# Seven-product gate matmuls widened to a fourth chunk pair, with the sum preparation rescheduled and the per-layer bias load reordered on GpSimd

A Trainium2 kernel in raw Bass, reviewed for correctness before it was run.

## The reference

~~~python
import math
import jax, jax.numpy as jnp
from jax import lax
import numpy as np
D_MODEL = 2048
BATCH = 1
SEQ = 256
DEPTH = 2
CHUNK = 64
A_HEADS = 8
A_HEAD_DIM = 128
IDX_HEADS = 16
IDX_DIM = 64
TOPK_MAX = 256
Q_BLOCK = 128
B_HEADS = 16
B_KV_HEADS = 2
B_HEAD_DIM = 64
WINDOW = 128
WIN_CHUNKS = WINDOW // CHUNK
D_FF = 4 * D_MODEL
N_BUCKETS = 32
MAX_DISTANCE = 128
EPS = 1e-6
A_WIDTH = A_HEADS * A_HEAD_DIM
B_WIDTH = B_HEADS * B_HEAD_DIM
B_KV_WIDTH = B_KV_HEADS * B_HEAD_DIM
IN_SPLITS = (A_WIDTH, A_WIDTH, A_WIDTH, IDX_HEADS * IDX_DIM, IDX_DIM, IDX_HEADS, B_WIDTH, B_KV_WIDTH, B_KV_WIDTH)
IN_WIDTH = sum(IN_SPLITS)
kernel_name = "hybrid_dsa_swa_gated_trunk"
def rmsnorm(x, g):
    xf = x.astype(jnp.float32)
    y = xf * lax.rsqrt(jnp.mean(xf * xf, axis=-1, keepdims=True) + EPS)
    return (y * g.astype(jnp.float32)).astype(x.dtype)
def t5_bucket(rel):
    half = N_BUCKETS // 2
    n = -rel
    ret = jnp.where(n < 0, half, 0)
    n = jnp.abs(n)
    max_exact = half // 2
    nf = jnp.maximum(n, 1).astype(jnp.float32)
    large = max_exact + (jnp.log(nf / max_exact) / math.log(MAX_DISTANCE / max_exact) * (half - max_exact)).astype(jnp.int32)
    large = jnp.minimum(large, half - 1)
    return ret + jnp.where(n < max_exact, n, large)
def dsa_branch(qa, ka, va, q_idx, k_idx, w_idx, bias_tab):
    bsz, seq = qa.shape[0], qa.shape[1]
    topk = min(TOPK_MAX, seq // 4)
    nb = seq // Q_BLOCK
    key_chunk = jnp.arange(seq, dtype=jnp.int32) // CHUNK
    def to_blocks(a):
        return jnp.swapaxes(a.reshape((bsz, nb, Q_BLOCK) + a.shape[2:]), 0, 1)
    starts = jnp.arange(nb, dtype=jnp.int32) * Q_BLOCK
    def block(args):
        q_b, qi_b, wi_b, start = args
        q_pos = start + jnp.arange(Q_BLOCK, dtype=jnp.int32)
        q_chunk = q_pos // CHUNK
        s_idx = jnp.einsum('bqhd,bsd->bqhs', qi_b, k_idx).astype(jnp.float32) * (IDX_DIM ** -0.5)
        w = wi_b.astype(jnp.float32) * (IDX_HEADS ** -0.5)
        score = jnp.einsum('bqh,bqhs->bqs', w, jax.nn.relu(s_idx))
        admissible = key_chunk[None, :] <= q_chunk[:, None]
        score = jnp.where(admissible[None], score, -jnp.inf)
        _, sel = lax.top_k(score, topk)
        k_sel = jax.vmap(lambda kb, ib: kb[ib])(ka, sel)
        v_sel = jax.vmap(lambda vb, ib: vb[ib])(va, sel)
        logits = jnp.einsum('bqhd,bqkhd->bhqk', q_b, k_sel).astype(jnp.float32) * (A_HEAD_DIM ** -0.5)
        rel = sel - q_pos[None, :, None]
        bias = bias_tab.astype(jnp.float32)[t5_bucket(rel)]
        logits = logits + jnp.transpose(bias, (0, 3, 1, 2))
        valid = (sel // CHUNK) <= q_chunk[None, :, None]
        logits = jnp.where(valid[:, None], logits, -jnp.inf)
        p = jax.nn.softmax(logits, axis=-1).astype(v_sel.dtype)
        return jnp.einsum('bhqk,bqkhd->bqhd', p, v_sel)
    out = lax.map(block, (to_blocks(qa), to_blocks(q_idx), to_blocks(w_idx), starts))
    return jnp.swapaxes(out, 0, 1).reshape(bsz, seq, A_WIDTH)
def swa_branch(qb, kb, vb, sinks, bias_tab):
    bsz, seq = qb.shape[0], qb.shape[1]
    nc = seq // CHUNK
    group = B_HEADS // B_KV_HEADS
    win = WIN_CHUNKS * CHUNK
    q = qb.reshape(bsz, nc, CHUNK, B_KV_HEADS, group, B_HEAD_DIM)
    def band(a):
        a = a.reshape(bsz, nc, CHUNK, B_KV_HEADS, B_HEAD_DIM)
        parts = []
        for w in range(WIN_CHUNKS - 1, -1, -1):
            parts.append(jnp.pad(a, ((0, 0), (w, 0), (0, 0), (0, 0), (0, 0)))[:, :nc])
        return jnp.concatenate(parts, axis=2)
    k = band(kb)
    v = band(vb)
    logits = jnp.einsum('bcqkgd,bcskd->bckgqs', q, k).astype(jnp.float32) * (B_HEAD_DIM ** -0.5)
    q_off = jnp.arange(CHUNK, dtype=jnp.int32)
    k_off = jnp.arange(win, dtype=jnp.int32) - (WIN_CHUNKS - 1) * CHUNK
    rel = k_off[None, :] - q_off[:, None]
    bias = bias_tab.astype(jnp.float32)[t5_bucket(rel)]
    bias = jnp.transpose(bias, (2, 0, 1)).reshape(B_KV_HEADS, group, CHUNK, win)
    logits = logits + bias[None, None]
    key_chunk = jnp.arange(nc, dtype=jnp.int32)[:, None] - (WIN_CHUNKS - 1) + jnp.arange(win, dtype=jnp.int32)[None, :] // CHUNK
    valid = key_chunk >= 0
    logits = jnp.where(valid[None, :, None, None, None, :], logits, -jnp.inf)
    sink = sinks.astype(jnp.float32).reshape(B_KV_HEADS, group)[None, None, :, :, None, None]
    m = jnp.maximum(jnp.max(logits, axis=-1, keepdims=True), sink)
    p = jnp.exp(logits - m)
    denom = jnp.sum(p, axis=-1, keepdims=True) + jnp.exp(sink - m)
    p = (p / denom).astype(v.dtype)
    o = jnp.einsum('bckgqs,bcskd->bcqkgd', p, v)
    return o.reshape(bsz, seq, B_WIDTH)
def setup_inputs(seed: int = 0) -> dict:
    key = jax.random.key(seed)
    ks = jax.random.split(key, 13)
    f32 = jnp.float32
    def w(k, shape, fan_in):
        return jax.random.normal(k, shape, f32) * (fan_in ** -0.5)
    return {
        "x": jax.random.normal(ks[0], (BATCH, SEQ, D_MODEL), f32),
        "w_in": w(ks[1], (DEPTH, D_MODEL, IN_WIDTH), D_MODEL),
        "w_gate": w(ks[2], (DEPTH, D_MODEL, 2 * D_MODEL), D_MODEL),
        "w_branch_a": w(ks[3], (DEPTH, A_WIDTH, D_MODEL), A_WIDTH),
        "w_branch_b": w(ks[4], (DEPTH, B_WIDTH, D_MODEL), B_WIDTH),
        "w_out": w(ks[5], (DEPTH, D_MODEL, D_MODEL), D_MODEL),
        "w_up": w(ks[6], (DEPTH, D_MODEL, D_FF), D_MODEL),
        "w_down": w(ks[7], (DEPTH, D_FF, D_MODEL), D_FF),
        "norm_mix": 1.0 + 0.02 * jax.random.normal(ks[8], (DEPTH, D_MODEL), f32),
        "norm_mlp": 1.0 + 0.02 * jax.random.normal(ks[9], (DEPTH, D_MODEL), f32),
        "sinks": 0.5 * jax.random.normal(ks[10], (DEPTH, B_HEADS), f32),
        "rel_bias": 0.1 * jax.random.normal(ks[11], (N_BUCKETS, A_HEADS + B_HEADS), f32),
        "final_norm": 1.0 + 0.02 * jax.random.normal(ks[12], (D_MODEL,), f32),
    }
def reference(x, w_in, w_gate, w_branch_a, w_branch_b, w_out, w_up, w_down, norm_mix, norm_mlp, sinks, rel_bias, final_norm):
    bsz, seq = x.shape[0], x.shape[1]
    offsets = [int(o) for o in np.cumsum(IN_SPLITS)[:-1]]
    bias_a = rel_bias[:, :A_HEADS]
    bias_b = rel_bias[:, A_HEADS:]
    for l in range(DEPTH):
        h = rmsnorm(x, norm_mix[l])
        proj = h @ w_in[l]
        qa, ka, va, qi, ki, wi, qb, kb, vb = jnp.split(proj, offsets, axis=-1)
        o_a = dsa_branch(
            qa.reshape(bsz, seq, A_HEADS, A_HEAD_DIM),
            ka.reshape(bsz, seq, A_HEADS, A_HEAD_DIM),
            va.reshape(bsz, seq, A_HEADS, A_HEAD_DIM),
            qi.reshape(bsz, seq, IDX_HEADS, IDX_DIM),
            ki, wi, bias_a)
        o_b = swa_branch(
            qb.reshape(bsz, seq, B_HEADS, B_HEAD_DIM),
            kb.reshape(bsz, seq, B_KV_HEADS, B_HEAD_DIM),
            vb.reshape(bsz, seq, B_KV_HEADS, B_HEAD_DIM),
            sinks[l], bias_b)
        gates = jax.nn.sigmoid(h @ w_gate[l])
        g_a, g_b = jnp.split(gates, 2, axis=-1)
        merged = g_a * (o_a @ w_branch_a[l]) + g_b * (o_b @ w_branch_b[l])
        x = x + merged @ w_out[l]
        h = rmsnorm(x, norm_mlp[l])
        x = x + jnp.square(jax.nn.relu(h @ w_up[l])) @ w_down[l]
    return rmsnorm(x, final_norm)
_drawn_inputs = setup_inputs
def setup_inputs(seed=0):
    import zlib
    import numpy as np
    out = dict(_drawn_inputs(seed))
    spreads = {}
    factors = {'sinks': 8.0, 'rel_bias': 3.303, 'final_norm': 2.921}
    for name, (base, spread) in spreads.items():
        noise = np.random.default_rng([zlib.crc32(name.encode()), seed]).standard_normal(out[name].shape)
        drawn = base * np.exp(spread * noise) if base else spread * noise
        out[name] = __import__('jax').numpy.asarray(drawn.astype(out[name].dtype))
    for name, factor in factors.items():
        out[name] = (out[name] * factor).astype(out[name].dtype)
    return out
~~~

## The kernel before

This version passed the check below.

Parts that the change does not touch are left out, as marked.

~~~python
from contextlib import ExitStack
import concourse.bass as bass
from concourse import mybir
ALU = mybir.AluOpType
ACT = mybir.ActivationFunctionType
AX = mybir.AxisListType
F32 = mybir.dt.float32
F32R = mybir.dt.float32r
BF16 = mybir.dt.bfloat16
P = 128
D = 2048
SEQ = 256
DEPTH = 2
TT = SEQ // P
KT = D // P
NB = 512
NBLK = D // NB
D_FF = 4 * D
GROUPS = D_FF // D
CHUNK = 64
A_HEADS, A_DIM = 8, 128
I_HEADS, I_DIM = 16, 64
B_HEADS, B_DIM, B_KV = 16, 64, 2
TOPK = SEQ // 4
N_BUCKETS = 32
EPS = 1e-6
MISC = I_DIM + I_HEADS + 2 * B_KV * B_DIM
O_KI, O_WI, O_KB, O_VB = 0, I_DIM, I_DIM + I_HEADS, I_DIM + I_HEADS + B_KV * B_DIM
REL = 384
SKEW = P * (REL + 1)
BIG = 1e30
OUTSIDE = -3.0e38
TAKEN = -3.4e38
RAW = 4
SLOTS = 4
WINDOW_KEYS = 192
CW = 2 * NB
C_MISC, N_MISC = 0, 8
C_WIN, N_WIN = 8, 10
C_MIXA = C_WIN + 8 * N_WIN
C_MIXB = C_MIXA + 12 * NBLK
C_OUT = C_MIXB + 12 * NBLK
C_MLP = C_OUT + 8 * NBLK
CHUNKS = C_MLP + GROUPS * 64
MAIN = CHUNKS - N_MISC
assert CHUNKS % RAW == 0 and C_OUT % RAW == 0 and C_MLP % RAW == 0
ACT_UNITS = N_WIN + 2 * NBLK + GROUPS * NBLK
DVE_UNITS = 2 * NBLK + NBLK + GROUPS * NBLK
PIECES = NB // P
QUARTERS = P // 32
E_MISC, E_QK, E_QB, E_M, E_XO, E_U, E_XD = 0, 1, 7, 9, 13, 17, 33
MOVES = 36
E_LAST = E_XD - 1
POOL_MOVES = E_LAST - E_U
TAKES = MOVES - E_M
LANDED = 16 * QUARTERS
X3_TURNS, T_FIRST = 2, 8
ROWS = A_HEADS + B_HEADS
COPIES = 8
BIAS_PIECES = P // COPIES
WARM = 256
JOBS = 16
IDX_AT, IDX_STEP, IDX_ROUNDS = C_WIN + 24, 2, 6
TOPK_AT = C_WIN + 40
A_AT, A_STEP = C_WIN + 56, 2
B_AT, B_STEP = C_MIXA + 4, 4
AHEAD = SLOTS
HALF = NB // 2
WIDE_UP = ((1, 3, 5), (), (1, 3, 5, 7), ())
WIDE = ((1, 3, 5), (1, 3, 5, 7), (1, 3, 5, 7), (1, 3, 5, 7))
AT_UP2, AT_UP0, AT_DOWN = 0, len(WIDE_UP[2]), len(WIDE_UP[2]) + len(WIDE_UP[0])
WIDE_AT = tuple(AT_DOWN + sum(len(w) for w in WIDE[:n]) for n in range(NBLK))
N_WIDE = AT_DOWN + sum(len(w) for w in WIDE)
WIDE_GATE = (1, 3, 5)
GATES_WIDE = NBLK * len(WIDE_GATE)
G_SUMS = len(WIDE_GATE)
LAYER_WIDE = GATES_WIDE + (GROUPS - 1) * N_WIDE + len(WIDE_UP[2])
LAYER_SIDES = NBLK + 2 * (GROUPS - 1) + 1
U_SUMS = (GROUPS - 1) * NBLK
SHARED = ((0, 1, 2, 3, 4, 5, 8, 9), (-2, -1, 2, 3, 4, 5, 6, 7))
H_SUMS = 4
B11, B22, B21, T1, T3, T2, T4 = range(7)
S1, S2, S3, S4 = range(4)
class Chain:
    def __init__(self, engine, semaphore):
        self.engine, self.semaphore, self.count = engine, semaphore, 0
    def link(self, instruction):
        self.count += 1
        instruction.then_inc(self.semaphore, 1)
        self.engine.wait_ge(self.semaphore, self.count)
def trunk_kernel(nc, x, w_misc, w_main, gains, sinks, rel_bias, onehot, final_gain, bias_rows, out):
    with ExitStack() as ctx:
        def sb(name, shape, dt=F32):
            return ctx.enter_context(nc.sbuf_tensor(name, shape, dt))
        def psum(name):
            return ctx.enter_context(nc.psum_tensor(name, [P, NB], F32))
        def sem(name):
            return ctx.enter_context(nc.semaphore(name))
        xs = sb("xs", [P, TT, D])
        h_hl = sb("h_hl", [P, 2, KT, SEQ], F32R)
        o_hl = sb("o_hl", [P, 2, KT, SEQ], F32R)
        qk = sb("qk", [P, 2, A_HEADS, SEQ])
        mixed_a = qk[:].rearrange("p a h s -> p (a h s)").rearrange("p (t d) -> p t d", t=TT)
        with nc.sbuf_tensor("qiv", [P, 8 * SEQ], F32) as qiv, nc.sbuf_tensor("qbT", [P, 8, SEQ], F32) as qbT:
            pass
        m_hl = sb("m_hl", [P, 2, KT // 2, SEQ], F32R)
        qiT = qiv[:, :].rearrange("p (j s) -> p j s", j=8)
        va = qiv[:, :].rearrange("p (t d) -> p t d", t=TT)
        with nc.sbuf_tensor("raw1_room", [P, CW], F32), nc.sbuf_tensor("kiT_kbT", [P, 2, SEQ], F32) as kiT_kbT, \
                nc.sbuf_tensor("ki2", [P, TT, 2, I_DIM], F32) as ki2, nc.sbuf_tensor("pen", [P, 3 * P], BF16) as pen, \
                nc.sbuf_tensor("best8", [P, TOPK // 8, 8], F32) as best8:
            pass
        raw1 = sb("raw1", [P, 2 * CW])
        with nc.sbuf_tensor("raw3_room", [P, CW], F32), nc.sbuf_tensor("misc", [P, TT, MISC], F32) as misc, \
                nc.sbuf_tensor("score", [P, 3 * P], F32) as score:
            pass
        raw3 = sb("raw3", [P, CW + TT * MISC + 3 * P])
        with nc.sbuf_tensor("w_hi3_room", [P, CW], F32), nc.sbuf_tensor("probs0", [P, 3 * P], F32) as probs0, \
                nc.sbuf_tensor("probs1", [P, 3 * P], F32) as probs1:
            pass
        w_hi3 = sb("w_hi3", [P, 7 * HALF], F32R)
        with nc.sbuf_tensor("w_lo3_room", [P, CW], F32), nc.sbuf_tensor("probsT0", [P, 3 * P], F32) as probsT0, \
                nc.sbuf_tensor("probsT1", [P, 3 * P], F32) as probsT1:
            pass
        w_lo3 = sb("w_lo3", [P, 7 * HALF], F32R)
        spread = sb("spread", [P, QUARTERS, PIECES, TT, 32])
        moved = sb("moved", [P, QUARTERS * PIECES * TT * 32])
        scratch = nc.dram_tensor("scratch", (P, NB * TT), F32, kind="Internal")
        bias_a = sb("bias_a", [P, A_HEADS, SEQ])
        with nc.sbuf_tensor("bias_b", [P, B_HEADS, WINDOW_KEYS], F32) as bias_b:
            pass
        s_hh = sb("s_hh", [P, 2, H_SUMS, 4 * P], F32R)
        stage = sb("stage", [P, TT, NB])
        stage2 = sb("stage2", [P, TT, NB])
        raw = [sb("raw0", [P, CW]), raw1, sb("raw2", [P, CW]), raw3]
        w_hi = [sb("w_hi0", [P, CW], F32R), sb("w_hi1", [P, 7 * HALF], F32R), sb("w_hi2", [P, CW], F32R), w_hi3]
# ... lines 137 to 328 left out
            for n in range(NBLK):
                load_x(n)
                load_misc(0, 2 * n, 2 * n + 2)
            load_layer(0)
            for l in range(1, DEPTH):
                load_misc(l, 0, N_MISC)
                load_layer(l)
            for t in range(TT):
                for i in range(2):
                    for by, n in ((normed, i), (normed_act, 2 + i)):
                        sp.wait_ge(by, 2 * t + i + 1)
                        sp.dma_start(out[t * P:(t + 1) * P, n * NB:(n + 1) * NB], xs[:, t, n * NB:(n + 1) * NB])\
                            .then_inc(stored, 16)
            sp.wait_ge(stored, 16 * NBLK * TT)
        @block.gpsimd
        def _(pool):
            nc.gpsimd.memset(ident[:], 1.0).then_inc(consts, 1)
            nc.gpsimd.memset(ident_bf[:], 1.0).then_inc(consts, 1)
            nc.gpsimd.memset(half_pow[:], -0.5).then_inc(consts, 1)
            pool.wait_ge(consts, 3)
            for t in (ident, ident_bf):
                nc.gpsimd.affine_select(out=t[:], in_=t[:], compare_op=ALU.is_equal, fill=0.0, base=0,
                                        pattern=[[-1, P]], channel_multiplier=1).then_inc(consts, 1)
            def power():
                nc.gpsimd.tensor_tensor(out=root[:], in0=eps_sq[:], in1=half_pow[:], op=ALU.pow).then_inc(root_ready, 1)
            pool.wait_ge(mean_ready, 1)
            power()
            pool.wait_ge(rows_out, 1)
            pool.dma_start(bass.AP(bias_rows.tensor, 0, [[SKEW, ROWS], [REL + 1, COPIES], [1, REL]]),
                           rows.unsqueeze(1).to_broadcast([ROWS, COPIES, REL])).then_inc(bias_stored, 16)
            pool.wait_ge(bias_stored, 16)
            for i in range(BIAS_PIECES):
                pool.dma_start(bias_a[i * COPIES:(i + 1) * COPIES],
                               bass.AP(bias_rows.tensor, P - 1 - i * COPIES, [[REL, COPIES], [SKEW, A_HEADS], [1, SEQ]]))\
                    .then_inc(bias_a_loaded, 16)
                if i % 2:
                    pool.wait_ge(bias_a_loaded, 16 * (i + 1))
            def load_bias_b(l):
                for i in range(BIAS_PIECES):
                    pool.dma_start(bias_b[i * COPIES:(i + 1) * COPIES],
                                   bass.AP(bias_rows.tensor, P - 1 - i * COPIES + SEQ - WINDOW_KEYS + A_HEADS * SKEW,
                                           [[REL, COPIES], [SKEW, B_HEADS], [1, WINDOW_KEYS]])).then_inc(bias_b_loaded, 16)
                    if i % 2:
                        pool.wait_ge(bias_b_loaded, 16 * (l * BIAS_PIECES + i + 1))
                nc.gpsimd.memset(bias_b[0:64, :, 128:192], BIG).then_inc(masked, 1)
                nc.gpsimd.memset(bias_b[64:128, :, 0:64], BIG).then_inc(masked, 1)
                pool.wait_ge(masked, 2 * (l + 1))
            def pass_on(l, e):
                size = NB // QUARTERS * TT
                pool.wait_ge(spread_ready, l * MOVES + e + 1)
                pool.dma_start(bass.AP(scratch, 0, [[NB * TT, P], [1, NB * TT]]),
                               spread[:].rearrange("p j k t s -> p (j k t s)")).then_inc(pool_stored, 16)
                pool.wait_ge(pool_stored, (l * POOL_MOVES + e - E_U + 1) * 16)
                dst = moved[:].rearrange("p (i e) -> p i e", i=QUARTERS)
                for jj in range(QUARTERS):
                    pool.dma_start(dst[32 * jj:32 * jj + 32],
                                   bass.AP(scratch, jj * size, [[NB * TT, 32], [32 * NB * TT, QUARTERS], [1, size]]))\
                        .then_inc(pool_landed, 16)
            def factor(i):
                pool.wait_ge(mean_ready, i + 1)
                power()
            for l in range(DEPTH):
                load_bias_b(l)
                if l:
                    factor(2 * l)
                pool.wait_ge(mixed, (l + 1) * NBLK)
                nc.gpsimd.memset(rest[:], 0.0).then_inc(rest_zero, 1)
                pool.wait_ge(rest_zero, l + 1)
                factor(2 * l + 1)
                for n in range(POOL_MOVES):
                    pass_on(l, E_U + n)
                if l < DEPTH - 1:
                    pool.wait_ge(multiplied, l * CHUNKS + C_MLP + 64 * (GROUPS - 1) + 24 + SLOTS)
            for t in range(TT):
                factor(2 * DEPTH + t)
        @block.tensor
        def _(pe):
            def turn_into(b, n, half):
                for j in range(2):
                    for t in range(TT):
                        col = n * NB + (2 * half + j) * P
                        last = nc.tensor.transpose(b[:, (j * TT + t) * P:(j * TT + t + 1) * P], xs[:, t, col:col + P], ident[:])
                last.then_inc(turned, 1)
            def seven_products(c, banks, lhs, sum_of, sides, chunks):
                hi, lo = w_hi[c % SLOTS], w_lo[c % SLOTS]
                first, final = c == chunks[0], c == chunks[-1]
                def block(t, kk):
                    return [lhs(part, 2 * c + kk, t) for part in range(2)]
                def sums(i):
                    return [sum_of(part, c // 2, i) for part in range(2)]
                def product(a, b, o, start, stop):
                    w = slice(b * HALF, (b + 1) * HALF)
                    a_hi, a_lo = a
                    nc.tensor.matmul(o, a_hi, hi[:, w], start=start, stop=False, skip_group_check=True)
                    nc.tensor.matmul(o, a_hi, lo[:, w], start=False, stop=False, skip_group_check=True)
                    return nc.tensor.matmul(o, a_lo, hi[:, w], start=False, stop=stop, skip_group_check=True)
                product(sums(S2), T2, sides[0][:, 0:HALF], first, False)
                product(block(0, 0), B11, sides[0][:, HALF:NB], False, final)
                product(sums(S1), T1, sides[1][:, 0:HALF], first, False)
                product(sums(S3), T3, sides[1][:, HALF:NB], False, final)
                product(sums(S4), B22, banks[0][:, 0:HALF], False, c == 7)
                product(block(0, 1), B21, banks[0][:, HALF:NB], False, c == 7)
                return product(block(1, 1), T4, banks[1][:, HALF:NB], False, c == 7)
            def unit(cl, chunks, lhs, banks, between=None, before=None, width=NB, hold=(), wide=(), sum_of=None, sides=None):
                if before:
                    before()
                for c in range(chunks):
                    for (at, s, v) in hold:
                        if at == c:
                            pe.wait_ge(s, v)
                    pe.wait_ge(lo_ready, cl + (RAW + c + 1))
                    if c in wide:
                        seven_products(c, banks, lhs, sum_of, sides, wide).then_inc(multiplied, 1)
                        continue
                    hi = w_hi[c % SLOTS][:, 0:2 * width].rearrange("p (k n) -> p k n", k=2)
                    lo = w_lo[c % SLOTS][:, 0:2 * width].rearrange("p (k n) -> p k n", k=2)
                    for kk in range(2):
                        k = 2 * c + kk
                        for t in range(TT):
                            a_hi, a_lo = lhs(0, k, t), lhs(1, k, t)
                            o = banks[t][:, 0:width]
                            fin = k == 2 * chunks - 1 or (7 in wide and k == 13)
                            nc.tensor.matmul(o, a_hi, hi[:, kk], start=(k == 0), stop=False)
                            nc.tensor.matmul(o, a_hi, lo[:, kk], start=False, stop=False)
                            last = nc.tensor.matmul(o, a_lo, hi[:, kk], start=False, stop=fin)
                    last.then_inc(multiplied, 1)
                    if between:
                        between(c)
# ... lines 457 to 614 left out
            for l in range(DEPTH):
# ... lines 616 to 651 left out
                def gate_b(n):
                    unit(l * CHUNKS + n * 12 + C_MIXB, 8, h_lhs, acc[0], None,
                         lambda: pe.wait_ge(act_took, l * ACT_UNITS + n + 14),
                         hold=[(1, h_sums_took, l * (G_SUMS + H_SUMS) + G_SUMS)] if n == 0 else (),
                         wide=WIDE_GATE, sum_of=h_sum, sides=wide_acc[0])
                def branch_b(n):
                    unit(l * CHUNKS + n * 12 + (C_MIXB + 8), 4, ob_lhs, acc[1], None,
# ... lines 659 to 730 left out
        def _(act):
# ... lines 732 to 874 left out
                split(0, 2 * n, MISC)
                split(0, 2 * n + 1, MISC)
                if n == 1:
                    first_squares(1)
            act.wait_ge(sq_done, 4)
            first_squares(2)
            for l in range(DEPTH):
                if l:
                    unit(l * CHUNKS, N_MISC, width=MISC, first=3, turns=lambda half: x3_hi(l, half))
                def take_misc():
                    unit_done(l * CHUNKS + N_MISC)
                    act.wait_ge(rms_ready, l * 2 + 1)
                    for t in range(TT):
                        nc.scalar.activation(misc[:, t, :], att[t][:, 0:MISC], ACT.Copy, scale=rms[:, 0, t:t + 1])
                        last = nc.scalar.activation(
                            ki2[:, t], att[t][:, 0:I_DIM].unsqueeze(1).to_broadcast([P, 2, I_DIM]), ACT.Copy,
                            scale=rms[:, 0, t:t + 1])
                    last.then_inc(misc_took, 1)
                def take_win(u):
                    unit_done(l * CHUNKS + (C_WIN + 8 * (u + 1)))
                    which = 2 if u in (2, 3) else 3 if u >= 8 else 0
                    if u not in (6, 7):
                        act.wait_ge(spread_ready, l * MOVES + (E_QK + u if u < 6 else E_QB + u - 8))
                    for t in range(TT):
                        dst = stage[:, t, :] if u not in (6, 7) else va[:, t, (u - 6) * NB:(u - 5) * NB]
                        last = nc.scalar.activation(dst, acc[u % 2][t][:], ACT.Copy, scale=rms[:, which, t:t + 1])
                    last.then_inc(act_took, 1)
                def win_jobs(u):
                    return lambda c: jobs_after(l, C_WIN + 8 * u + c - AHEAD)
                def take_rows():
                    act.wait_ge(rows_ready, 1)
                    nc.scalar.activation(rows, turn[0:ROWS, 0:REL], ACT.Copy).then_inc(rows_out, 1)
                def win_place(u):
                    if u == 0:
                        def first_place():
                            if l == 0:
                                take_rows()
                            place(l, E_MISC, kiT_kbT[:], 2)
                        return first_place
                    if u <= 6:
                        j, k = (u - 1) % 2, (u - 1) // 2
                        dst = qiT if k == 0 else qk[:, k - 1]
                        return lambda: place(l, E_QK + u - 1, dst[:, 4 * j:4 * j + 4, :])
                    return (lambda: place(l, E_QB, qbT[:, 0:4, :])) if u == 9 else None
                for u in range(N_WIN):
                    unit(l * CHUNKS + (C_WIN + 8 * u), 8,
                         take=(lambda u=u: take_win(u - 1)) if u else take_misc, taken=win_place(u),
                         jobs=win_jobs(u))
                def take_gate(cl_end, branches):
                    unit_done(cl_end)
                    act.wait_ge(dve_took, branches + 1)
                    act.wait_ge(spread_ready, l * MOVES + E_M)
                    for t in range(TT):
                        last = nc.scalar.activation(stage[:, t, :], acc[0][t][:], ACT.Tanh, scale=rms[:, 1, t:t + 1])
                    last.then_inc(act_took, 1)
                def gate_sums_hi(n):
                    act.wait_ge(h_summed, l * (G_SUMS + H_SUMS) + n + 1)
                    nc.scalar.activation(s_hh[:, 0, n, :], sums_f, ACT.Copy).then_inc(h_sums_hi, 1)
                for n in range(NBLK):
                    unit(l * CHUNKS + (C_MIXA + 12 * n), 8, phase=(C_MIXA + 12 * n) % RAW, take=(lambda: take_win(9)) if n == 0 else None,
                         taken=(lambda: place(l, E_QB + 1, qbT[:, 4:8, :])) if n == 0 else None,
                         jobs=lambda c, n=n: jobs_after(l, C_MIXA + 12 * n + c - AHEAD),
                         then={6: lambda: gate_sums_hi(0)} if n == NBLK - 1 else ())
                    unit(l * CHUNKS + (C_MIXA + 12 * n + 8), 4, phase=(C_MIXA + 12 * n + 8) % RAW,
                         take=lambda n=n: take_gate(l * CHUNKS + (C_MIXA + 12 * n + 8), l * DVE_UNITS + n),
                         jobs=lambda c, n=n: jobs_after(l, C_MIXA + 12 * n + 8 + c - AHEAD),
                         then={0: lambda: gate_sums_hi(1), 2: lambda: gate_sums_hi(2)} if n == NBLK - 1 else ())
                def m_dst(n, part):
                    return o_hl[:, part, 4 * n:4 * n + 4, :] if n < 2 else m_hl[:, part, 4 * n - 8:4 * n - 4, :]
                def gate_side(n):
                    unit_done(l * CHUNKS + (C_MIXB + 12 * n + 8))
                    act.wait_ge(dve_took, l * DVE_UNITS + (4 + n + 1))
                    act.wait_ge(spread_ready, l * MOVES + E_M)
                    nc.scalar.activation(stage[:, 0, HALF:NB], wide_acc[0][0][:, HALF:NB], ACT.Copy).then_inc(sides_out, 1)
                def gate_tanh(n):
                    act.wait_ge(up_summed, l * LAYER_SIDES + n + 1)
                    for t in range(TT):
                        last = nc.scalar.activation(stage[:, t, :], stage[:, t, :], ACT.Tanh, scale=rms[:, 1, t:t + 1])
                    last.then_inc(act_took, 1)
                def gate_steps(n):
                    return lambda i: 3 * (l * LAYER_WIDE + n * len(WIDE_GATE) + i + 1)
                for n in range(NBLK):
                    unit(l * CHUNKS + (C_MIXB + 12 * n), 8, then={0: lambda n=n: gate_tanh(n - 1)} if n else (),
                         wide=WIDE_GATE, steps=gate_steps(n))
                    unit(l * CHUNKS + (C_MIXB + 12 * n + 8), 4, at={3: lambda n=n: gate_side(n)},
                         then={0: lambda n=n: hi_moved(l, E_M + n - 1, m_dst(n - 1, 0))} if n else ())
                def x_hi(n):
                    hi_moved_x(l, E_XO + n, n, 2 * l + 1)
                def h_sums(n):
                    act.wait_ge(h_summed, l * (G_SUMS + H_SUMS) + G_SUMS + n + 1)
                    nc.scalar.activation(s_hh[:, 0, n, :], sums_f, ACT.Copy).then_inc(h_sums_hi, 1)
                for n in range(NBLK):
                    def x_squares(n=n):
                        act.wait_ge(dve_took, l * DVE_UNITS + (8 + n + 1))
                        square_block(n - 1, l * (2 * NBLK) + (NBLK + n - 1))
                    then = {0: lambda: gate_tanh(3), 7: lambda: hi_moved(l, E_M + 3, m_dst(3, 0))} if n == 0 else \
                        {1: lambda n=n: x_hi(n - 2), 2: lambda n=n: h_sums(n - 2)} if n >= 2 else {}
                    if n == NBLK - 1:
                        then[7] = lambda: x_hi(2)
                    if n:
                        then[3] = x_squares
                    unit(l * CHUNKS + (C_OUT + 8 * n), 8, then=then)
                def take_side(g, n, end):
                    unit_done(end)
                    act.wait_ge(spread_ready, g * NBLK + (l * MOVES + E_U + n))
                    nc.scalar.activation(stage[:, 0, HALF:NB], wide_acc[n % NBLK // 2][0][:, HALF:NB], ACT.Copy)\
                        .then_inc(sides_out, 1)
                def square_u(g, n):
                    act.wait_ge(relued, g * NBLK + (l * (GROUPS * NBLK) + n + 1))
                    nc.scalar.activation(stage[:], stage[:], ACT.Square).then_inc(act_took, 1)
                def take_up(g, n, end, bank):
                    unit_done(end)
                    if n == 0:
                        act.wait_ge(rms_ready, l * 2 + 2)
                    act.wait_ge(spread_ready, g * NBLK + (l * MOVES + E_U + n))
                    for t in range(TT):
                        last = nc.scalar.activation(stage[:, t, :], acc[bank][t][:], ACT.Relu, scale=rms[:, 0, t:t + 1])
                    last.then_inc(relued, 1)
                    square_u(g, n)
                def take_summed(g, n, count):
                    act.wait_ge(up_summed, count)
                    for t in range(TT):
                        last = nc.scalar.activation(stage[:, t, :], stage[:, t, :], ACT.Relu, scale=rms[:, 0, t:t + 1])
                    last.then_inc(relued, 1)
                    square_u(g, n)
                def u_moved(g, n):
                    b = n % NBLK
                    hi_moved(l, E_U + n, o_hl[:, 0, 4 * b:4 * b + 4, :], g)
                def u_sums_hi(g, n):
# ... lines 1004 to 1070 left out
        def _(dve):
# ... lines 1072 to 1321 left out
                split(0, 2 * n + 1, MISC)
            first_squares(3)
            dve.wait_ge(tab_in, 32)
            nc.vector.tensor_scalar(tab[:, :], tab[:, :], -1.0, None, ALU.mult).then_inc(tab_neg, 1)
            dve.wait_ge(sinks_in, 16)
            nc.vector.tensor_scalar(nsink[:], nsink[:], -1.0, None, ALU.mult).then_inc(tab_neg, 1)
            dve.wait_ge(tab_neg, 2)
            for l in range(DEPTH):
                carried[0] = 0
                if l:
                    unit(l * CHUNKS, N_MISC, width=MISC, first=3, turns=lambda half: x3_lo(l, half))
                def take_keys():
                    rms_factors(l * (2 * NBLK) + NBLK, l * 2 + 1)
                    dve.wait_ge(misc_took, l + 1)
                    spread_keys(l)
                def take_stage(u):
                    dve.wait_ge(act_took, l * ACT_UNITS + (u + 1))
                    spread_block(l, E_QK + u if u < 6 else E_QB + u - 8, stage)
                for u in range(N_WIN):
                    take = take_keys if u == 0 else (lambda u=u: take_stage(u - 1)) if u <= 6 or u == 9 else None
                    unit(l * CHUNKS + (C_WIN + 8 * u), 8, take=take, jobs=lambda c, u=u: jobs_after(l, C_WIN + 8 * u + c - AHEAD))
                def cols(n):
                    return slice(n * NB, (n + 1) * NB)
                def take_branch_a(n):
                    unit_done(l * CHUNKS + (C_MIXA + 12 * (n + 1)))
                    dve.wait_ge(act_took, l * ACT_UNITS + (10 + n + 1))
                    for t in range(TT):
                        last = nc.vector.scalar_tensor_tensor(out=mixed_a[:, t, cols(n)], in0=stage[:, t, :], scalar=1.0,
                                                              in1=acc[1][t][:], op0=ALU.add, op1=ALU.mult)
                    last.then_inc(dve_took, 1)
                def take_branch_b(n):
                    unit_done(l * CHUNKS + (C_MIXB + 12 * (n + 1)))
                    dve.wait_ge(act_took, l * ACT_UNITS + (14 + n + 1))
                    for t in range(TT):
                        last = nc.vector.scalar_tensor_tensor(out=stage2[:, t, :], in0=stage[:, t, :], scalar=1.0,
                                                              in1=acc[1][t][:], op0=ALU.add, op1=ALU.mult)
                    last.then_inc(dve_took, 1)
                    dve.wait_ge(dve_took, l * DVE_UNITS + (4 + n + 1 + 1))
                    nc.vector.tensor_tensor(stage2[:], stage2[:], mixed_a[:, :, cols(n)], ALU.add).then_inc(mixed, 1)
                    dve.wait_ge(mixed, l * NBLK + (n + 1))
                    spread_block(l, E_M + n, stage2)
                def gate_sums(n):
                    hi, lo = (h_hl[:, part, PIECES * n + 2:PIECES * n + 4, :].rearrange("p k s -> p (k s)").bitcast(F32)
                              for part in range(2))
                    both = stage2[:, 1, :]
                    a11, a21, a12, a22 = (both[:, i * P:(i + 1) * P] for i in range(4))
                    s1, s2, s3, s4 = (sums_f[:, i * P:(i + 1) * P] for i in range(4))
                    chain.link(nc.vector.tensor_tensor(both, hi, lo, ALU.add))
                    nc.vector.tensor_tensor(s3, a21, a11, ALU.subtract)
                    chain.link(nc.vector.tensor_tensor(s1, a21, a22, ALU.add))
                    chain.link(nc.vector.tensor_tensor(s2, s1, a11, ALU.subtract))
                    nc.vector.tensor_tensor(s4, a12, s2, ALU.subtract).then_inc(h_summed, 1)
                def gate_sums_lo(n):
                    dve.wait_ge(h_sums_hi, l * (G_SUMS + H_SUMS) + n + 1)
                    nc.vector.tensor_tensor(s_hh[:, 1, n, :], sums_f, s_hh[:, 0, n, :].bitcast(F32), ALU.subtract)\
                        .then_inc(h_sums_took, 1)
                def gate_sums_next(n):
                    gate_sums_lo(n)
                    gate_sums(n + 1)
                for n in range(NBLK):
                    unit(l * CHUNKS + (C_MIXA + 12 * n), 8, phase=(C_MIXA + 12 * n) % RAW, take=(lambda n=n: take_branch_a(n - 1)) if n else (lambda: take_stage(9)),
                         jobs=lambda c, n=n: jobs_after(l, C_MIXA + 12 * n + c - AHEAD),
                         then={5: lambda: gate_sums(0), 7: lambda: gate_sums_next(0)} if n == NBLK - 1 else ())
                    unit(l * CHUNKS + (C_MIXA + 12 * n + 8), 4, phase=(C_MIXA + 12 * n + 8) % RAW,
                         jobs=lambda c, n=n: jobs_after(l, C_MIXA + 12 * n + 8 + c - AHEAD),
                         then={1: lambda: gate_sums_next(1), 3: lambda: gate_sums_lo(2)} if n == NBLK - 1 else ())
                def m_dst(n, part):
                    return o_hl[:, part, 4 * n:4 * n + 4, :] if n < 2 else m_hl[:, part, 4 * n - 8:4 * n - 4, :]
                def add_up_sides(g, n, i):
                    z, w = wide_acc[n // 2]
                    at = g * 2 + (l * LAYER_SIDES + i)
                    steps = g * 6 + 3 * (l * LAYER_SIDES + i)
                    quarters = stage[:].rearrange("p t (h c) -> p (t h) c", h=2)
                    dve.wait_ge(sides_out, at + 1)
                    nc.vector.tensor_tensor(side_sum, z[:, 0:HALF], quarters[:, 1, :], ALU.add).then_inc(up_step, 1)
                    dve.wait_ge(up_step, steps + 1)
                    nc.vector.tensor_tensor(quarters[:, 0::3, :], side_sum.unsqueeze(1).to_broadcast([P, 2, HALF]),
                                            w[:].rearrange("p (h c) -> p h c", h=2), ALU.subtract).then_inc(up_step, 1)
                    dve.wait_ge(up_step, steps + 2)
                    nc.vector.tensor_tensor(quarters[:, 2, :], quarters[:, 3, :], w[:, 0:HALF], ALU.subtract).then_inc(up_step, 1)
                    nc.vector.tensor_tensor(stage[:, 0, :], acc[0][0][:], stage[:, 0, :], ALU.add)
                    dve.wait_ge(up_step, steps + 3)
                    nc.vector.tensor_tensor(stage[:, 1, :], acc[0][1][:], stage[:, 1, :], ALU.add).then_inc(up_summed, 1)
                def gate_steps(n):
                    return lambda i: 3 * (l * LAYER_WIDE + n * len(WIDE_GATE) + i)
                for n in range(NBLK):
                    unit(l * CHUNKS + (C_MIXB + 12 * n), 8,
                         take=(lambda n=n: take_branch_b(n - 1)) if n else (lambda: take_branch_a(3)),
                         wide=WIDE_GATE, steps=gate_steps(n))
                    then = {3: lambda n=n: add_up_sides(0, 0, n)}
                    if n:
                        then[0] = lambda n=n: lo_moved(l, E_M + n - 1, m_dst(n - 1, 0), m_dst(n - 1, 1))
                    unit(l * CHUNKS + (C_MIXB + 12 * n + 8), 4, then=then)
                def add_to_x(cl_end, n, scale=None, bank=None):
                    unit_done(cl_end)
                    bank = n % 2 if bank is None else bank
                    for t in range(TT):
                        xb = xs[:, t, cols(n)]
                        if scale is None:
                            last = nc.vector.tensor_tensor(xb, acc[bank][t][:], xb, ALU.add)
                        else:
                            last = nc.vector.scalar_tensor_tensor(out=xb, in0=acc[bank][t][:], scalar=scale, in1=xb,
                                                                  op0=ALU.mult, op1=ALU.add)
                    last.then_inc(dve_took, 1)
                def spread_x(e, n, units):
                    dve.wait_ge(dve_took, l * DVE_UNITS + (units + 1))
                    spread_block(l, e, xs[:, :, cols(n)])
                def sum_tiles():
                    return [sums_f[:, i * P:(i + 1) * P].rearrange("p (i s) -> p i s", i=QUARTERS) for i in range(4)]
                def sums_of_h(n):
                    g0, g1 = (gain[:, 2 * l + 1, k:k + 1] for k in range(PIECES * n + 2, PIECES * n + 4))
                    x11, x21, x12, x22 = (moved_pieces()[:, a] for a in range(4, 8))
                    a22, a11 = (scaled[:, i * P:(i + 1) * P].rearrange("p (i s) -> p i s", i=QUARTERS) for i in range(2))
                    s1, s2, s3, s4 = sum_tiles()
                    nc.vector.tensor_scalar(a22, x22, g1, None, ALU.mult)
                    chain.link(nc.vector.tensor_scalar(a11, x11, g0, None, ALU.mult))
                    nc.vector.scalar_tensor_tensor(out=s3, in0=x21, scalar=g0, in1=a11, op0=ALU.mult, op1=ALU.subtract)
                    chain.link(nc.vector.scalar_tensor_tensor(out=s1, in0=x21, scalar=g0, in1=a22, op0=ALU.mult, op1=ALU.add))
                    chain.link(nc.vector.tensor_tensor(s2, s1, a11, ALU.subtract))
                    nc.vector.scalar_tensor_tensor(out=s4, in0=x12, scalar=g1, in1=s2, op0=ALU.mult, op1=ALU.subtract)\
                        .then_inc(h_summed, 1)
                def x_lo(n):
                    lo_moved_x(l, E_XO + n, n, 2 * l + 1)
                    if n < H_SUMS:
                        sums_of_h(n)
                def h_sums(n):
                    dve.wait_ge(h_sums_hi, l * (G_SUMS + H_SUMS) + G_SUMS + n + 1)
                    nc.vector.tensor_tensor(s_hh[:, 1, n, :], sums_f, s_hh[:, 0, n, :].bitcast(F32), ALU.subtract)\
# ... lines 1450 to 1607 left out
def kernel(x, w_in, w_gate, w_branch_a, w_branch_b, w_out, w_up, w_down, norm_mix, norm_mlp, sinks, rel_bias, final_norm):
# ... lines 1609 to 1652 left out
    d = {k: nc.dram_tensor("in_" + k, v.shape, F32, kind="ExternalInput").ap() for k, v in arrays.items()}
    bias_rows = nc.dram_tensor("bias_rows", (A_HEADS + B_HEADS, SKEW), F32, kind="Internal").ap()
    out = nc.dram_tensor("out", (SEQ, D), F32, kind="ExternalOutput").ap()
# ... lines 1656 to 1661 left out
~~~

## The change

The branch-B gate matmul already replaces eight block products by seven on chunks 1, 3 and 5; this version does so on chunk 7 as well, saving TensorE work in each of the four gate blocks. A fourth set of activation sums is therefore prepared. The sum / hi / lo hand-off between VectorE and ScalarE starts two chunks earlier in the last branch-A block, so that it still ends before the gate units begin. On GpSimd, the layer's norm factor is now computed before the branch-B bias table is reloaded, so the norm no longer waits behind that load.

~~~diff
--- before.py
+++ after.py
@@ -70,9 +70,9 @@
 WIDE = ((1, 3, 5), (1, 3, 5, 7), (1, 3, 5, 7), (1, 3, 5, 7))
 AT_UP2, AT_UP0, AT_DOWN = 0, len(WIDE_UP[2]), len(WIDE_UP[2]) + len(WIDE_UP[0])
 WIDE_AT = tuple(AT_DOWN + sum(len(w) for w in WIDE[:n]) for n in range(NBLK))
 N_WIDE = AT_DOWN + sum(len(w) for w in WIDE)
-WIDE_GATE = (1, 3, 5)
+WIDE_GATE = (1, 3, 5, 7)
 GATES_WIDE = NBLK * len(WIDE_GATE)
 G_SUMS = len(WIDE_GATE)
 LAYER_WIDE = GATES_WIDE + (GROUPS - 1) * N_WIDE + len(WIDE_UP[2])
 LAYER_SIDES = NBLK + 2 * (GROUPS - 1) + 1
@@ -387,11 +387,11 @@
             def factor(i):
                 pool.wait_ge(mean_ready, i + 1)
                 power()
             for l in range(DEPTH):
-                load_bias_b(l)
                 if l:
                     factor(2 * l)
+                load_bias_b(l)
                 pool.wait_ge(mixed, (l + 1) * NBLK)
                 nc.gpsimd.memset(rest[:], 0.0).then_inc(rest_zero, 1)
                 pool.wait_ge(rest_zero, l + 1)
                 factor(2 * l + 1)
@@ -933,13 +933,13 @@
                 for n in range(NBLK):
                     unit(l * CHUNKS + (C_MIXA + 12 * n), 8, phase=(C_MIXA + 12 * n) % RAW, take=(lambda: take_win(9)) if n == 0 else None,
                          taken=(lambda: place(l, E_QB + 1, qbT[:, 4:8, :])) if n == 0 else None,
                          jobs=lambda c, n=n: jobs_after(l, C_MIXA + 12 * n + c - AHEAD),
-                         then={6: lambda: gate_sums_hi(0)} if n == NBLK - 1 else ())
+                         then={4: lambda: gate_sums_hi(0), 6: lambda: gate_sums_hi(1)} if n == NBLK - 1 else ())
                     unit(l * CHUNKS + (C_MIXA + 12 * n + 8), 4, phase=(C_MIXA + 12 * n + 8) % RAW,
                          take=lambda n=n: take_gate(l * CHUNKS + (C_MIXA + 12 * n + 8), l * DVE_UNITS + n),
                          jobs=lambda c, n=n: jobs_after(l, C_MIXA + 12 * n + 8 + c - AHEAD),
-                         then={0: lambda: gate_sums_hi(1), 2: lambda: gate_sums_hi(2)} if n == NBLK - 1 else ())
+                         then={0: lambda: gate_sums_hi(2), 2: lambda: gate_sums_hi(3)} if n == NBLK - 1 else ())
                 def m_dst(n, part):
                     return o_hl[:, part, 4 * n:4 * n + 4, :] if n < 2 else m_hl[:, part, 4 * n - 8:4 * n - 4, :]
                 def gate_side(n):
                     unit_done(l * CHUNKS + (C_MIXB + 12 * n + 8))
@@ -1380,12 +1380,13 @@
                     gate_sums(n + 1)
                 for n in range(NBLK):
                     unit(l * CHUNKS + (C_MIXA + 12 * n), 8, phase=(C_MIXA + 12 * n) % RAW, take=(lambda n=n: take_branch_a(n - 1)) if n else (lambda: take_stage(9)),
                          jobs=lambda c, n=n: jobs_after(l, C_MIXA + 12 * n + c - AHEAD),
-                         then={5: lambda: gate_sums(0), 7: lambda: gate_sums_next(0)} if n == NBLK - 1 else ())
+                         then={3: lambda: gate_sums(0), 5: lambda: gate_sums_next(0), 7: lambda: gate_sums_next(1)}
+                         if n == NBLK - 1 else ())
                     unit(l * CHUNKS + (C_MIXA + 12 * n + 8), 4, phase=(C_MIXA + 12 * n + 8) % RAW,
                          jobs=lambda c, n=n: jobs_after(l, C_MIXA + 12 * n + 8 + c - AHEAD),
-                         then={1: lambda: gate_sums_next(1), 3: lambda: gate_sums_lo(2)} if n == NBLK - 1 else ())
+                         then={1: lambda: gate_sums_next(2), 3: lambda: gate_sums_lo(3)} if n == NBLK - 1 else ())
                 def m_dst(n, part):
                     return o_hl[:, part, 4 * n:4 * n + 4, :] if n < 2 else m_hl[:, part, 4 * n - 8:4 * n - 4, :]
                 def add_up_sides(g, n, i):
                     z, w = wide_acc[n // 2]
~~~

## The check

The check is the build for the chip, then a run in the instruction-level simulator with its race detector on. The run must end, and the outputs must be finite and agree with the reference within bounds. The ways it can end:

A. it passes
B. a data race: two accesses to the same memory (SBUF, PSUM or DRAM) that nothing orders, a PSUM bank conflict among them
C. a semaphore race: a wait that different increments can meet, or an increment or clear that is not ordered with a wait and can change what the wait sees
D. deadlock or hang: instructions wait on each other for ever, whether the build finds the cycle, the simulator stops, or the run times out
E. NaN or inf turns up in an output or on the way
F. wrong values: finite, but they differ from the reference by more than the check allows
G. a read of memory that was never written or still holds another tile's data, or an access out of bounds
H. the build refuses the kernel: no space, an operand or instruction that the hardware rules do not allow, or a check of the builder such as low-precision accumulation
I. the chip stops the program with an error

## The review, before the run

**PSUM groups at chunk 7.** `unit` already covers a wide last chunk: `fin = k == 2 * chunks - 1 or (7 in wide and k == 13)`. `seven_products` sets `stop` for the main banks with `c == 7` and for the side banks with `final`, now chunk 7 instead of 5. `start=first` still falls on chunk 1 only. The B11 and S3 products land in the other half of a side bank whose bits that start cleared, so they overwrite. `WIDE[1]` to `WIDE[3]` and `WIDE_UP[2]` use the same tuple (1, 3, 5, 7). Safe.

**Side readers.** `gate_side` waits `unit_done(l * CHUNKS + (C_MIXB + 12 * n + 8))`, which covers chunk 7. The next gate unit starts only after `act_took` reaches `n + 14`. For n ≥ 1 that is `gate_tanh(n - 1)`, which follows `up_summed`. The banks are not overwritten early.

**Slots.** Chunk 7 uses slot 3, with 7*HALF = 1792 columns. Its tail overlays `probs0/1` and `probsT0/1`, and the raw tail overlays `misc` and `score`. Chunk 3 of the same unit already wrote those tails in the old version, so no new lifetime appears.

**Indices.** `gate_sums(3)` reads pieces 14:16 of 16. `s_hh` has H_SUMS = 4 entries, so index 3 fits, and `c // 2` is 3. The weight halves need no visible host reordering: B11, B22, B21 are consecutive quarters of the raw chunk.

**Counts.** G_SUMS becomes 4, GATES_WIDE 16, LAYER_WIDE 16 + 66 + 4 = 86. The visible waits use these names: `h_summed`, `h_sums_hi`, `h_sums_took`, the step lambdas, and the PE hold at chunk 1. Per layer, `h_sums_took` gets 4 gate increments and the hold asks for `l * 8 + 4`.

**Hand-off order.** Counting twelve chunks across the two units:
- VectorE: sums 0 at 3; lo 0 and sums 1 at 5; lo 1 and sums 2 at 7; lo 2 and sums 3 at 9; lo 3 at 11.
- ScalarE: hi 0 to hi 3 at 4, 6, 8 and 10.

Each wait names work earlier in the other engine's stream, so no cycle forms. `sums_f` is rewritten only after `gate_sums_lo` has waited for ScalarE's read. The PE hold at C_MIXB+1 needs a VectorE step that itself needs PE only to about C_MIXA+43.

**Reuse of `s_hh` by the MLP sums.** `h_sums(0)` comes after the split of C_OUT+18. That split's slot reuse implies PE is past about C_OUT+14, well after the last gate product.

**Least trusted place: starting two chunks earlier.** `s_hh` lies over `bias_b`, so hi 0 at chunk 4 destroys bias for heads 0 to 2, and lo 0 at chunk 5 hits heads 10 to 13. Branch-B jobs must have finished reading it. In block 3, `jobs_after` receives C_MIXA+32+c. Eight steps from C_MIXA+4 with B_STEP 4 put the last start at C_MIXA+32, c = 0, or c = 2 if a second job follows two later. The bias is combined with PSUM logits, most likely on VectorE. Those reads then precede `gate_sums(0)` at c = 3 in VectorE order, and ScalarE waits for `h_summed`. A later drain would touch probabilities and outputs, not bias. The job bodies are not shown, nor is the home of `sums_f`; `stage2` also becomes scratch two chunks sooner. A bias read at c ≥ 4 could give a race or a read of memory that holds another tile's data.

**GpSimd reorder.** Layer 0 is unchanged. In layer 1, `factor(2)` needs only layer 0's residual, and the wait on `multiplied` still precedes the load, protecting TensorE's reads of `s_hh`. A consumer could have leaned on `root_ready` to imply that the bias was loaded. In layer 0, however, no `power()` lies between the load and the branch-B jobs, so an explicit wait on the load must already exist. `mixed` is waited for after the load, so no cycle arises.

**Numerics.** One more Winograd-style chunk with hi/lo operands adds rounding of the kind already accepted on three chunks. The gates feed layer 1's top-k selection, leaving a small risk of a flip.

Chances: A 75%, B 9%, C 2%, D 4%, E 1%, F 6%, G 1%, H 1%, I 1%.

Forecast: A

## The result

The version failed with a data race.

~~~text
RaceCondition: Serialization hazard (Pool instruction with Q7 core 4 writing SBUF partitions 64-79 then Pool instruction with Q7 core 0 writing SBUF partitions 64-79): the earlier instruction is Pool instruction #124 and engine Pool is only synchronized with Pool instructions through #48 when the current instruction issues; two Q7 cores both reading, or both writing, the same 16 SBUF partitions at the same time can corrupt data and hang the Pool engine (seen on trn2 hardware). Make the Pool engine wait for the earlier instruction's completion before it issues the current one.
Earlier instruction:
I-2960 :  PL TensorTensor wait:S[mean_ready]>=3 out=[dt.float32@root_set:[[2, 128], [1, 2]]] in=[dt.float32@eps_sq_set:[[2, 128], [1, 2]], dt.float32@half_pow_set:[[2, 128], [1, 2]]] op=AluOpType.pow  update:S[root_ready]++1
Current instruction:
I-2986 :  PL Memset out=[dt.float32@bias_b_set+196608:[[3072, 64], [192, 16], [1, 64]]] mode=Const constant=1900671690  update:S[masked]++1
~~~

## The repair

A later version passed the same check. Against the failing version:

~~~diff
--- before.py
+++ after.py
@@ -384,18 +384,19 @@
                     pool.dma_start(dst[32 * jj:32 * jj + 32],
                                    bass.AP(scratch, jj * size, [[NB * TT, 32], [32 * NB * TT, QUARTERS], [1, size]]))\
                         .then_inc(pool_landed, 16)
             def factor(i):
                 pool.wait_ge(mean_ready, i + 1)
                 power()
             for l in range(DEPTH):
                 if l:
                     factor(2 * l)
+                    pool.wait_ge(root_ready, 2 * l + 1)
                 load_bias_b(l)
                 pool.wait_ge(mixed, (l + 1) * NBLK)
                 nc.gpsimd.memset(rest[:], 0.0).then_inc(rest_zero, 1)
                 pool.wait_ge(rest_zero, l + 1)
                 factor(2 * l + 1)
                 for n in range(POOL_MOVES):
                     pass_on(l, E_U + n)
                 if l < DEPTH - 1:
                     pool.wait_ge(multiplied, l * CHUNKS + C_MLP + 64 * (GROUPS - 1) + 24 + SLOTS)
~~~

## Why

**The fault.** The patch moved `factor(2 * l)` ahead of `load_bias_b(l)` in the GpSimd loop and put no wait on its completion between them.

**Which instructions these are.**
- The earlier instruction waits `mean_ready` for 3. `factor(i)` waits for `i + 1`, so this is `factor(2)`, called at l = 1. Its `power()` writes `root[:]` over 128 partitions and increments `root_ready`.
- The current instruction starts at element 196608 of `bias_b`, whose rows hold 3072 elements. 196608 / 3072 = 64, and the pattern covers 64 partitions and columns 0 to 63. It is the second memset, `bias_b[64:128, :, 0:64]`.

**Why the tool objects.** The two write different tensors, so no byte is shared. The hazard is per Q7 core. The 128-partition power has core 4 on partitions 64-79. For the memset that starts at partition 64, the tool names core 0 on those same partitions, so cores appear to be counted from the instruction's first partition. Two cores may then write one group of 16 partitions, and nothing makes core 0 wait for core 4. The first memset covers partitions 0-63. By the same counting its cores 0 to 3 sit where the power's cores 0 to 3 sat, which fits with the second memset being the one reported.

**What lies between them orders nothing.** `load_bias_b` issues 16 DMAs and waits on `bias_b_loaded` after every second one. Those waits prove that the DMAs landed, not that the power finished. `pool.wait_ge(masked, 2 * (l + 1))` comes only after both memsets.

**Why the old order passed.** There the memsets came first, and the `masked` wait closed them before `factor(2)` issued. The Pool compute instruction ahead of the layer-1 memsets was layer 0's `factor(1)`. Between the two stood the `spread_ready` waits of `pass_on` and the `multiplied` wait, and the data they signal is computed from that factor: `take_up` waits `rms_ready` at n = 0. At l = 0 the `if l:` skips the moved factor. The power before the loop is followed by the `rows_out` wait, which presumably carries its completion, although the lines that turn `root_ready` into `rms_ready` are left out.

**The repair.** The one added line is `pool.wait_ge(root_ready, 2 * l + 1)` after the factor. `root_ready` gets 1 from the power before the loop, 2 from `factor(1)` and 3 from `factor(2)`. At l = 1 the wait asks for 3, which only the completion of `factor(2)` can reach. Every Q7 core has therefore finished the power before the memsets issue. This is a real order and a cure, not a way to quiet the checker. The new order, factor before load, is kept.

**What has nothing to do with it.** The wider `WIDE_GATE`, the fourth gate sum and the new `then` steps stand unchanged in the repaired version, which passed.

**Not settled.** The output does not name Pool #48. If each DMA counts as one Pool instruction, the 75 DMAs of layer 0's `pass_on` calls (15 moves of five) between `factor(1)` and `factor(2)` put #48 on `factor(1)`. The wait could also sit just before the memsets, so that the bias DMAs need not wait for the power; that is not run.

## On a chip

The tool's message says that two Q7 cores writing the same 16 partitions at once can corrupt data and hang the Pool engine, and that this was seen on trn2 hardware. The Trainium skill's "GPSIMD Engine Reference" supports the missing order: consecutive Pool instructions are no barrier between Q7 cores. In this kernel a two-element power is followed by 16 DMAs and their waits before the memset, so an actual overlap looks unlikely; no chip run is shown.

## The review in hindsight

The review missed the fault in its paragraph on the moved call: "In layer 1, `factor(2)` needs only layer 0's residual, and the wait on `multiplied` still precedes the load". It checked the inputs of the factor, the consumers of the bias and the TensorE reads of `s_hh`. It did not ask whether the power is complete when the memsets that now follow it on the Pool queue issue. The race it did name was a late read of `bias_b` as it is overwritten, a different place.

The visible Pool block was enough to find the missing order; that a start at partition 64 puts other cores on those partitions is known here from the tool's message alone. Listing the Pool compute instructions in the new order gives `power()`, then the memsets of partitions 0-63 and 64-127, with only `bias_b_loaded` waits between. In the old order `pool.wait_ge(masked, 2 * (l + 1))` stood between the memsets and the power, and the move took the power out from behind it. The same block puts `pool.wait_ge(consts, 3)` and `pool.wait_ge(rest_zero, l + 1)` directly after its other memsets, while `power()` has no wait on its own completion. The memset that starts at partition 64 was the sign that cores and partitions might not line up with a 128-partition neighbour.

The count of the sums, the PSUM flags at chunk 7 and the conclusion that the hand-off was safe all stand: the repaired version keeps them and passed.

## What to carry to other kernels

When a GpSimd compute instruction is moved, list the Pool instructions before and after it and find the wait that proves each earlier one complete; program order and waits on unrelated DMAs do not count. Give special care to neighbours with different start partitions, since two Q7 cores can then touch the same 16 partitions even when the tensors share no byte. A wait that used to follow one instruction may have ordered its neighbour as well, so after a reorder check whether the moved instruction now needs a wait on its own semaphore.
